# A change to a kernel

A Trainium2 kernel in raw Bass. Each change is traced through the code before it is run; then its result is given, and at the end why.

## The inputs

From the reference program:

~~~python
D_MODEL = 1024
BATCH = 1
SEQ = 256
DEPTH = 1
MEM_LEN = 256
MEM_HEADS = 4
MEM_HEAD_DIM = D_MODEL // MEM_HEADS
A_HEADS = 8
A_HEAD_DIM = 64
A_WIDTH = A_HEADS * A_HEAD_DIM
MOBA_BLOCK = 256
MOBA_TOPK = 3
B_HEADS = 4
B_QK_DIM = 64
B_V_DIM = 2 * B_QK_DIM
B_QK_WIDTH = B_HEADS * 2 * B_QK_DIM
B_WIDTH = B_HEADS * B_V_DIM
MIX_WIDTH = A_WIDTH + B_WIDTH
IN_WIDTH = 3 * A_WIDTH + 2 * B_QK_WIDTH + B_WIDTH
IN_SPLITS = [A_WIDTH, 2 * A_WIDTH, 3 * A_WIDTH, 3 * A_WIDTH + B_QK_WIDTH, 3 * A_WIDTH + 2 * B_QK_WIDTH]
N_ATT_HEADS = A_HEADS + B_HEADS
REL_BUCKETS = 32
REL_MAX_DIST = 128
D_FF = -(-8 * D_MODEL // (3 * 256)) * 256
Q_BLOCK = 128
EPS = 1e-6
NEG_INF = -1e30
DEPTH_2 = 2
HEAD_DIM = 64
ATTN_Q_HEADS = 8
ATTN_KV_HEADS = 2
ATTN_GROUP = ATTN_Q_HEADS // ATTN_KV_HEADS
WINDOW = 128
ATTN_BLOCK = 128
ROPE_THETA = 10000.0
ATTN_WIDTH = ATTN_Q_HEADS * HEAD_DIM
KV_WIDTH = ATTN_KV_HEADS * HEAD_DIM
CONV_WIDTH = D_MODEL // 2
SHORT_CONV_K = 3
GLA_HEADS = 4
def setup_inputs(seed=0):
    out = dict(first_inputs(seed))
    for name, value in second_inputs(seed + 1).items():
        if name != "x":
            out[name + "_2"] = value
    return out
def setup_inputs(seed=0):
    import zlib
    import numpy as np
    out = dict(_drawn_inputs(seed))
    spreads = {}
    factors = {'moba_out_g': 3.037,
     'diff_subln_g': 3.437,
     'cross_norm_g': 8.0,
     'mem_norm_g': 8.0,
     'ffn_norm_g': 3.022,
     'ffn_conv_b_2': 3.083,
     'ple_norm_2': 5.677,
     'hy_q_norm_2': 8.0,
     'hy_k_norm_2': 8.0,
     'gla_gate_bias_2': 2.961,
     'gla_o_norm_2': 3.019,
     'hy_sinks_2': 6.493}
    for name, (base, spread) in spreads.items():
        noise = np.random.default_rng([zlib.crc32(name.encode()), seed]).standard_normal(out[name].shape)
        drawn = base * np.exp(spread * noise) if base else spread * noise
        out[name] = __import__('jax').numpy.asarray(drawn.astype(out[name].dtype))
    for name, factor in factors.items():
        out[name] = (out[name] * factor).astype(out[name].dtype)
    return out
~~~

## The kernel

This version passes the check below. Parts that the changes do not touch are left out, as marked.

~~~python
from contextlib import ExitStack
import math
import numpy as np
import concourse.bass as bass
from concourse import mybir
F32 = mybir.dt.float32
F32R = mybir.dt.float32r
I32 = mybir.dt.int32
U8 = mybir.dt.uint8
ALU = mybir.AluOpType
ACT = mybir.ActivationFunctionType
AX_X = mybir.AxisListType.X
P = 128
T = 256
TT = T // P
DM = 1024
KT = DM // P
FF = 2816
FT = FF // P
U = 3
CHUNK = 16 * P
AHEAD = 2
EPS = 1e-6
# ... lines 24 to 31 left out
C_IDENT, C_ONES, C_HALF, C_ROT, C_SWAP, C_WIN, C_FREQ = 0, 128, 256, 384, 512, 640, 896
# ... lines 33 to 41 left out
N_PARAM = _n
CONV_COL = N_PARAM
N_CONV = 2 * 3 * 2 * FT
CONVB_COL = CONV_COL + N_CONV
# ... lines 46 to 50 left out
W_IN_Q = 6
FIRST, COUNT, FIRST_OUT = {}, {}, {}
# ... lines 53 to 58 left out
class Counts:
    def __init__(self, engine):
        self.engine, self.taken, self.sent = engine, {}, {}
        self.per_turn = {}
    def next(self, sem, events=1):
        self.taken[sem] = self.taken.get(sem, 0) + events
        return self.taken[sem]
    def one(self, sem):
        self.sent[sem] = self.sent.get(sem, 0) + 1
        return 1
# ... lines 69 to 97 left out
def program(nc, io, out):
    with ExitStack() as stack:
        place = {"at": (nc.sbuf_base + 31) // 32 * 32}
        def at(name, offset, shape, dtype=F32):
            return nc.alloc_sbuf_tensor_at(name, [P] + shape, dtype, offset=offset)
        def sb(name, shape, dtype=F32, size=None):
            offset = place["at"]
            nbytes = int(np.prod(shape)) * (1 if dtype == U8 else 4) if size is None else size
            place["at"] = offset + (nbytes + 31) // 32 * 32
            return at(name, offset, shape, dtype)
        raw = sb("raw", [U, CHUNK])
        w_hi = sb("w_hi", [U, CHUNK], F32R)
# ... lines 110 to 115 stand in the diff
        sq_sum = sb("sq_sum", [2 * T])
        mean_sq = sb("mean_sq", [2 * T])
        rough = sb("rough", [2 * T])
        newton = sb("newton", [2 * T])
        rstd = sb("rstd", [T])
        rstd_mem = sb("rstd_mem", [T])
        rstd_tok = sb("rstd_tok", [TT])
        rstd_mem_tok = sb("rstd_mem_tok", [TT])
# ... lines 124 to 139 left out
        ones = const[:, C_ONES:C_ONES + P]
# ... lines 141 to 145 left out
        H = place["at"]
        H_SIZE = 52 * 1024
        TR = H + H_SIZE
        assert TR + 20 * 1024 <= nc.sbuf_usable_end, (TR + 20 * 1024, nc.sbuf_usable_end)
        KB = 1024
        qkv = at("qkv", H, [20, T])
        v_tok = at("v_tok", H + 24 * KB, [TT, DM])
        scores = at("scores", H + 32 * KB, [8, 3 * P])
        probs_t = at("probs_t", H + 44 * KB, [4, 512])
        att_a = at("att_a", H, [4, T])
        mem_v = at("mem_v", H + 16 * KB, [TT, DM])
        att_b = at("att_b", H + 12 * KB, [4, T])
        bias_tab = at("bias_tab", TR, [ATT_HEADS, 2 * P])
        mem_k = at("mem_k", TR + 12 * KB, [KT, T])
# ... lines 160 to 165 left out
        q_mem = at("q_mem", H + 24 * KB, [KT, T])
        C = (at("c_hi", H + 32 * KB, [KT, T], F32R), at("c_lo", H + 44 * KB, [KT, T], F32R))
        scores_mem = at("scores_mem", H + 32 * KB, [8, T])
# ... lines 169 to 172 left out
        up_z = at("up_z", TR + 3 * KB, [U, T])
        gate_act = at("gate_act", TR + 6 * KB, [U, T])
        hid = at("hid", TR + 9 * KB, [U, T])
# ... lines 176 to 181 stand in the diff
        p_hi = at("p_hi", H + 46 * KB, [2, T], F32R)
        p_lo = at("p_lo", H + 48 * KB, [2, T], F32R)
        ple_z = at("ple_z", TR, [2, 2, T])
# ... lines 185 to 187 left out
        hy_v = at("hy_v", H + 18 * KB, [TT, P])
# ... lines 189 to 219 left out
        D = [stack.enter_context(nc.psum_tensor(f"d{i}", [P, 512], F32)) for i in range(5)]
        STAT = 4
        bias_dram = nc.dram_tensor("bias_dram", (SKEW, ATT_HEADS * N_DIST), F32, kind="Internal").ap()
        def sem(name):
            return stack.enter_context(nc.semaphore(name))
        loaded = [sem(f"loaded{i}") for i in range(U)]
        hi_done, lo_done = sem("hi_done"), sem("lo_done")
        first_half_loaded, first_half_hi, first_half_lo = sem("first_half_loaded"), sem("first_half_hi"), sem("first_half_lo")
        chunk_done, evicted = sem("chunk_done"), sem("evicted")
        full_dve, full_act = sem("full_dve"), sem("full_act")
        drained_dve, drained_act = sem("drained_dve"), sem("drained_act")
        x_ready, x_gated = sem("x_ready"), sem("x_gated")
        x_hi_done, x_split = sem("x_hi_done"), sem("x_split")
        sq_done, sq_total, sq_for_pe = sem("sq_done"), sem("sq_total"), sem("sq_for_pe")
        mean_done, rough_done = sem("mean_done"), sem("rough_done")
        max_done, exp_done, probs_done = sem("max_done"), sem("exp_done"), sem("probs_done")
        mixed_ready = sem("mixed_ready")
        lam_dots_done, lam_exp_done = sem("lam_dots_done"), sem("lam_exp_done")
        gate_done, act_done, tap_done, conv_done = sem("gate_done"), sem("act_done"), sem("tap_done"), sem("conv_done")
        hid_done, hid_hi_done, hid_split = sem("hid_done"), sem("hid_hi_done"), sem("hid_split")
        p_hi_done, p_split = sem("p_hi_done"), sem("p_split")
        angles_done, rope_done, qk_gained, qk_rotated, sink_done = (
            sem(s) for s in ("angles_done", "rope_done", "qk_gained", "qk_rotated", "sink_done"))
        lr_full, lr_hi_done, lr_split, o_squared = sem("lr_full"), sem("lr_hi_done"), sem("lr_split"), sem("o_squared")
        lr_ready, logit_done, soft_done, decay_done, expo_done, level_ready, gla_scores_done, silu_done = (
            sem(s) for s in ("lr_ready", "logit_done", "soft_done", "decay_done", "expo_done", "level_ready",
                             "gla_scores_done", "silu_done"))
        got_x = [sem(f"got_x{i}") for i in range(KT // 2)]
        got_const, got_par, got_conv, got_mem, got_bias, got_small, got_rope, got_p, got_gla = (sem(s) for s in (
            "got_const", "got_par", "got_conv", "got_mem", "got_bias", "got_small", "got_rope", "got_p", "got_gla"))
        bias_stored, masked_row, out_stored = sem("bias_stored"), sem("masked_row"), sem("out_stored")
        cleared = sem("cleared")
        act_own, dve_own, pool_own = sem("act_own"), sem("dve_own"), sem("pool_own")
# ... lines 253 to 259 left out
        def over(ap, n):
            return ap.unsqueeze(1).broadcast_to([P, n, ap.shape[-1]])
        def along(ap, n):
            return ap.unsqueeze(2).broadcast_to([P, ap.shape[-1], n])
        def flat(ap):
            return ap.rearrange("p a t -> p (a t)")
        def tile_at(ap, j):
            return flat(ap)[:, bass.ds(j * T, T)]
        def as_tiles(ap, width=T):
            return ap.rearrange("p (f t) -> p f t", t=width)
        def pair_at(ap, j):
            return as_tiles(flat(ap)[:, bass.ds(j * 2 * T, 2 * T)])
        def right_halves(ap, n):
            return ap.rearrange("p (b x t) -> p b x t", x=2, t=n)[:, :, 1, :]
        def maps_of(b, t):
            return range(b % 2 + 4 * (b // 2), 4 * (b // 2) + (4 if t else 8), 2)
# ... lines 276 to 281 stand in the diff
        @block.sync
        def _(sp):
            count = Counts(sp)
            def load(c, slot):
                if reused(c):
                    sp.wait_ge(lo_done, c - (U - 1))
                sp.dma_start(raw[:, slot, :], io["weights"][bass.ds(c, 1)].rearrange("o p c -> p (o c)")).then_inc(loaded[slot], 16)
            def stream(first, last):
                count.each(last - first, lambda i, im: load(i + first, (im + first) % U))
            sp.dma_start(par[:, 0:N_PARAM], io["par"][:, 0:N_PARAM]).then_inc(got_par, 16)
            for i in range(KT // 2):
                sp.dma_start(x[:, 2 * i:2 * i + 2, :], io["x_t"][:, 2 * i:2 * i + 2, :]).then_inc(got_x[i], 16)
# ... lines 294 to 301 stand in the diff
            lambdas = io["diff_lambda"].rearrange("l a b -> (l a b)").partition_broadcast(P)
            sp.dma_start(lam_in[:].rearrange("p a b -> p (a b)"), lambdas).then_inc(got_small, 16)
            sp.dma_start(sinks[:], io["hy_sinks_2"].rearrange("l h -> (l h)").partition_broadcast(P)).then_inc(got_small, 16)
            sp.dma_start(mem_t[:], io["mem_t"]).then_inc(got_mem, 16)
            for c in range(3, 6):
                load(c, c % U)
            sp.wait_ge(drained_act, 1)
            copies = bias_rows[0:ATT_HEADS, :].unsqueeze(1).broadcast_to([ATT_HEADS, SKEW, N_DIST])
            sp.dma_start(bias_dram.rearrange("s (h c) -> h s c", h=ATT_HEADS), copies).then_inc(bias_stored, 16)
            load(6, 6 % U)
# ... lines 312 to 317 left out
            sp.dma_start(par[:, CONV_COL:N_PCOLS], io["par"][:, CONV_COL:N_PCOLS]).then_inc(got_conv, 16)
# ... lines 319 to 333 left out
        def _(pe):
# ... lines 335 to 337 left out
            def acquire(b):
                if b in free_at:
                    pe.wait_ge(*free_at[b])
            def fill(b, last, full, drained):
                if last is not None:
                    last.then_inc(full, 1)
                due[drained] = due.get(drained, 0) + 1
                free_at[b] = (drained, due[drained])
                return free_at[b]
            def mm(out, lhsT, rhs, start=True, stop=True):
                return pe.matmul(out, lhsT, rhs, start=start, stop=stop, skip_group_check=True)
            def turn(out, src, n=P):
                return pe.transpose(out, src, ident[0:n, 0:n])
# ... lines 351 to 385 left out
            def turn_scale(scale, evictions):
                pe.wait_ge(evicted, evictions)
                acquire(STAT)
                for t in range(TT):
                    last = turn(D[STAT][:, t * P:(t + 1) * P], scale[:, t * P:(t + 1) * P])
                fill(STAT, last, full_dve, drained_dve)
# ... lines 392 to 411 left out
            def norm_sum(squares=SQUARES, bank=STAT):
                pe.wait_ge(sq_total, count.next(sq_total))
                acquire(bank)
                fill(bank, mm(D[bank][:, 0:T], ones, squares[0][:, 0:T]), full_dve, mean_done)
            def outputs(name, moving):
                def body(j, jm):
                    early = isinstance(j, int)
                    chunk(name, j, jm, moving, fresh=early and j == 0)
                    if early and j == 1:
                        norm_sum()
                count.each(COUNT[name], body)
            for j in range(W_IN_Q):
                if j < 4:
                    chunk("w_in", j, j % U, A, fresh=j == 0)
                else:
                    chunk_tokens("w_in", j, j % U, A)
                if j == 1:
                    pe.wait_ge(got_const, 16)
                    norm_sum()
                    pe.wait_ge(got_small, count.next(got_small, 16 * 4))
                    pe.wait_ge(masked_row, count.next(masked_row))
                    by_distance = mm(D[0][0:ATT_HEADS, 0:N_DIST], table[0:N_BUCKETS + 1, :], onehot[0:N_BUCKETS + 1, :])
                    fill(0, by_distance, full_act, drained_act)
# ... lines 435 to 466 stand in the diff
            def whole_place(h):
                return D[2 + h // 2][:, (h % 2) * T:(h % 2 + 1) * T]
            chunk("w_in", W_IN_Q, W_IN_Q % U, A)
# ... lines 470 to 487 stand in the diff
            chunk_tokens("w_in", 10, 1, A)
            chunk_tokens("w_in", 11, 2, A)
            chunk("w_ck", 0, 0, B, fresh=True)
            pe.wait_ge(evicted, COUNT["w_in"])
            pe.wait_ge(probs_done, count.next(probs_done, 2))
            weigh_values(4, lambda t, h: v_tok[:, t, 512 + h * P:512 + (h + 1) * P], whole_place, 2, scores, probs_t)
            chunk("w_ck", 1, 1, B)
            for b in range(2):
                pe.wait_ge(sq_for_pe, count.next(sq_for_pe))
                acquire(b)
                for f in range(2):
                    last = mm(D[b][:, f * T:(f + 1) * T], ones, sq[:, b, f * T:(f + 1) * T])
# ... lines 500 to 517 stand in the diff
            turned = {}
            for step in range(5):
                if step < 4:
                    acquire(step % 2)
                    for s in range(2):
                        for t in range(TT):
                            last = turn(D[step % 2][:, s * T + t * P:s * T + (t + 1) * P], scores_mem[:, t * 4 + step, s * P:(s + 1) * P])
                    turned[step] = fill(step % 2, last, full_act, drained_act)
                if step >= 1:
                    h = step - 1
                    b = 2 + h % 2
                    pe.wait_ge(*turned[h])
                    pe.wait_ge(evicted, FIRST_OUT["w_cv"] + h + 1)
# ... lines 531 to 535 left out
                    last.then_inc(full_act, 1)
# ... lines 537 to 552 left out
            for i in range(3):
                pe.wait_ge(sq_for_pe, count.next(sq_for_pe))
# ... lines 555 to 675 left out
        def _(act):
            count = Counts(act)
            count.per_turn = {s: 16 for s in loaded}
            def fn(out, in_, func=ACT.Copy, **kw):
                return act.activation(out, in_, func, **kw)
            def split_hi(c, slot):
# ... lines 682 to 686 left out
                fn(w_hi[:, slot, :], raw[:, slot, :]).then_inc(hi_done, 1)
            def ahead(name, j, jm):
                split_hi(j + (FIRST[name] + AHEAD), (FIRST[name] + jm + AHEAD) % U)
# ... lines 690 to 693 left out
            def hi_parts(moving, first, src, gains=None):
                for f in range(len(src)):
                    scale = {} if gains is None else {"scale": gains[f]}
                    fn(moving[0][:, first + f, :], src[f], **scale).then_inc(x_hi_done, 1)
# ... lines 698 to 700 left out
            def squares(i, src, to=SQUARES, gain=None):
# ... lines 702 to 707 left out
                last.then_inc(sq_done, 1)
# ... lines 709 to 712 left out
            def opening(name):
                ahead(name, 0, 0)
                ahead(name, 1, 1)
                rough_rstd()
            def rough_rstd(width=T, m=mean_sq, r=rough, preload=True):
                if preload:
                    act.preload_act_table(ACT.Abs_reciprocal_sqrt)
                act.wait_ge(mean_done, count.next(mean_done))
                fn(r[:, 0:width], m[:, 0:width], ACT.Abs_reciprocal_sqrt).then_inc(rough_done, 1)
            def exps(s, t, maps, cols):
                act.wait_ge(max_done, count.next(max_done))
                for m in range(maps):
                    last = fn(s[:, m, cols], s[:, m, cols], ACT.Exp, bias=neg_max[:, t, m:m + 1], accum_out=row_sum[:, t, m:m + 1])
                last.then_inc(exp_done, 1)
            def from_bank(out, in_):
# ... lines 728 to 741 stand in the diff
                return after
            def residual(name, moving, gain, g0=0):
                for j in range(COUNT[name]):
                    ahead(name, j, j % U)
                    act.wait_ge(evicted, out_count(name, j))
                    prep_pair(moving, gain, g0, x, j)
            act.wait_ge(got_par, 16)
            for i in range(KT // 2):
                act.wait_ge(got_x[i], 16)
                hi_parts(A, 2 * i, [x[:, 2 * i + f, :] for f in range(2)], [pcol("mix_norm_g", 2 * i + f) for f in range(2)])
                if i == 0:
                    act.wait_ge(first_half_loaded, 16)
                    fn(w_hi[:, 0, 0:CHUNK // 2], raw[:, 0, 0:CHUNK // 2]).then_inc(first_half_hi, 1)
                if i == 1:
                    act.wait_ge(loaded[0], count.next(loaded[0], 16))
                    fn(w_hi[:, 0, CHUNK // 2:CHUNK], raw[:, 0, CHUNK // 2:CHUNK]).then_inc(hi_done, 1)
# ... lines 758 to 760 left out
            for j in range(1, W_IN_Q):
                if j > 1:
                    ahead("w_in", j, j % U)
                if j == 1:
                    from_bank(bias_rows[0:ATT_HEADS, :], D[0][0:ATT_HEADS, 0:N_DIST])
                    act.wait_ge(lam_dots_done, count.next(lam_dots_done))
                    fn(lam_exp[:], lam_dot[:], ACT.Exp).then_inc(lam_exp_done, 1)
                if j == 3:
                    act.wait_ge(got_mem, 16)
                    act.wait_ge(evicted, 1)
                    for i in range(KT // 2):
                        prep_pair(B, "mem_norm_g", 0, mem_t, i)
            ahead("w_in", W_IN_Q, W_IN_Q % U)
# ... lines 774 to 786 stand in the diff
            ahead("w_ck", 0, 0)
            act.wait_ge(chunk_done, COUNT["w_in"])
            act.wait_ge(mixed_ready, count.next(mixed_ready))
            hi_parts(A, 0, [att_a[:, f, :] for f in range(4)], [pcol("moba_out_g", f) for f in range(4)])
            ahead("w_ck", 1, 1)
            rough_rstd(2 * T)
            rough_rstd(2 * T, sq[:, 0, :], sq[:, 1, :], preload=False)
            ahead("w_ck", 2, 2)
            for b in range(2):
                act.wait_ge(mixed_ready, count.next(mixed_ready))
                hi_parts(A, 4 + 2 * b, [att_b[:, 2 * b + f, :] for f in range(2)], [subln_g[:, 0:1]] * 2)
            ahead("w_ck", 3, 0)
            residual("w_out", C, "cross_norm_g")
            opening("w_cq")
            for j in range(2, COUNT["w_cq"]):
                ahead("w_cq", j, j % U)
# ... lines 803 to 805 left out
            for step in range(5):
                if step < 4:
                    from_bank(probs_t[:, step, :], D[step % 2][:])
                if step >= 1:
                    h = step - 1
                    act.wait_ge(full_act, count.next(full_act))
                    hi_parts(A, 2 * h, [D[2 + h % 2][:, d * T:(d + 1) * T] for d in range(2)])
            residual("w_co", B, "ffn_norm_g")
            def hidden_hi(j, jm, ring):
                act.wait_ge(hid_done, count.next(hid_done))
                fn(tile_at(hid_hi, j), ring[:, jm % U, :]).then_inc(hid_hi_done, 1)
# ... lines 817 to 819 left out
            def gated_body(j, jm):
# ... lines 821 to 826 left out
                fn(gate_act[:, jm, :], gate_z[:, jm, :], ACT.Silu).then_inc(act_done, 1)
# ... lines 828 to 841 left out
            fn(cos_t[:], rope_r[:, 1, :], ACT.Sin).then_inc(rope_done, 1)
            hy_ahead(2)
            for i in range(3):
                act.wait_ge(evicted, out_count("hy_in", i))
                tiles = slice(2 * i, min(2 * i + 2, 5))
                fn(flat(hy_rot[:, tiles, :]), flat(hy[:, tiles, :]), ACT.Square).then_inc(sq_for_pe, 1)
# ... lines 848 to 854 left out
            for t, cols in ((1, slice(P, 3 * P)), (0, slice(0, P))):
                act.wait_ge(max_done, count.next(max_done))
                fn(hy_sink[:, t, :], hy_sink[:, t, :], ACT.Exp).then_inc(sink_done, 1)
# ... lines 858 to 863 left out
            for i in range(2):
                act.wait_ge(mixed_ready, count.next(mixed_ready))
# ... lines 866 to 868 left out
            def conv_ffn(layer, moving, ple_moving):
                name = f"up{layer}"
                def column(base, tap, f, j):
                    return par[:, bass.ds(j + (base + ((layer - 1) * tap[1] + tap[0]) * 2 * FT + f * FT), 1)]
                def gelu(j, jm):
                    act.wait_ge(conv_done, count.next(conv_done))
                    fn(conv_gelu[:, jm % U, :], conv_out[:, jm % U, 0, :], ACT.Gelu).then_inc(act_done, 1)
                def body(j, jm):
                    early = isinstance(j, int)
                    if early and j == 0:
                        opening(name)
                    elif not early or j > 1:
# ... lines 881 to 888 stand in the diff
                    if not early or j >= 1:
                        gelu(j - 1, jm + 2)
# ... lines 891 to 897 left out
                fn(flat(p_hi), flat(p_in)).then_inc(p_hi_done, 1)
# ... lines 899 to 901 left out
                for j in range(COUNT[f"gate{layer}"]):
# ... lines 903 to 905 left out
                    act.wait_ge(evicted, out_count(f"gate{layer}", j))
                    fn(flat(ple_sig[:, j % 2, :, :]), flat(ple_z[:, j % 2, :, :]), ACT.Sigmoid).then_inc(act_done, 1)
                    if 0 < j < 3:
                        ahead(f"gate{layer}", j, j % U)
                    if layer == 1 and j == 1:
                        act.wait_ge(got_gla, count.next(got_gla, 16 * 3))
                        fn(flat(gla_wlr_hi), flat(gla_wlr)).then_inc(lr_hi_done, 1)
# ... lines 913 to 919 left out
            def decays(i):
                act.wait_ge(decay_done, count.next(decay_done))
                e = flat((gla_e, gla_z)[i % 2])
                fn(e, e, ACT.Exp, scale=1.0 / 16.0).then_inc(expo_done, 1)
# ... lines 924 to 928 left out
            fn(flat(gla_e), flat(gla_e), ACT.Exp).then_inc(act_own, count.one(act_own))
            act.wait_ge(act_own, count.sent[act_own])
            fn(flat(gla_e), flat(gla_e), ACT.Ln, bias=ones[:, 0:1]).then_inc(soft_done, 1)
# ... lines 932 to 961 left out
        def _(dve):
            count = Counts(dve)
            def mul(out, a, b):
                return dve.tensor_tensor(out, a, b, ALU.mult)
            def add(out, a, b):
                return dve.tensor_tensor(out, a, b, ALU.add)
            def sub(out, a, b):
                return dve.tensor_tensor(out, a, b, ALU.subtract)
            def fused(out, a, scalar, b, op0, op1):
                return dve.scalar_tensor_tensor(out, a, scalar, b, op0, op1)
# ... lines 972 to 977 left out
            def ahead(name, j, jm):
                split_lo(j + (FIRST[name] + AHEAD), (FIRST[name] + jm + AHEAD) % U)
# ... lines 980 to 995 left out
            def mean(bank, features, width=T, m=mean_sq):
                dve.wait_ge(full_dve, count.next(full_dve))
                dve.tensor_scalar(m[:, 0:width], D[bank][:, 0:width], 1.0 / features, EPS, ALU.mult, ALU.add).then_inc(mean_done, count.one(mean_done))
            def refine(to, width=T, m=mean_sq, r=rough):
                dve.wait_ge(rough_done, count.next(rough_done))
                m, r, n = m[:, 0:width], r[:, 0:width], newton[:, 0:width]
                dve.wait_ge(mean_done, count.sent[mean_done])
                fused(n, m, -0.5, r, ALU.mult, ALU.mult).then_inc(dve_own, count.one(dve_own))
                dve.wait_ge(dve_own, count.sent[dve_own])
                mul(n, n, r).then_inc(dve_own, count.one(dve_own))
                dve.wait_ge(dve_own, count.sent[dve_own])
                fused(to[:, 0:width], n, 1.5, r, ALU.add, ALU.mult).then_inc(dve_own, count.one(dve_own))
                dve.wait_ge(dve_own, count.sent[dve_own])
            def token_norm(to=rstd):
                mean(STAT, DM)
                refine(to)
# ... lines 1012 to 1025 left out
            def evict(name, j, jm, to, scale=rstd, split=True):
                mul(to, bank_of(name, j, jm), over(scale[:], 2)).then_inc(evicted, count.one(evicted))
                if split:
                    ahead(name, j, jm)
# ... lines 1030 to 1035 left out
            def residual(name, moving, gain, g0=0):
                for j in range(COUNT[name]):
                    pair = x[:, 2 * j:2 * j + 2, :]
# ... lines 1039 to 1046 left out
            for i in range(KT // 2):
                dve.wait_ge(got_x[i], 16)
                prep_pair(A, "mix_norm_g", 0, x, i)
                if i == 0:
                    dve.wait_ge(first_half_hi, 1)
                    half = slice(0, CHUNK // 2)
                    sub(w_lo[:, 0, half], raw[:, 0, half], w_hi[:, 0, half].bitcast(F32)).then_inc(first_half_lo, 1)
# ... lines 1054 to 1058 left out
            def evict_tokens(name, j, to, scale, split=True):
                mul(to, bank_of(name, j, j % U), along(scale[:], 2 * P)).then_inc(evicted, count.one(evicted))
                if split:
                    ahead(name, j, j % U)
            def turned_scale(to):
                dve.wait_ge(full_dve, count.next(full_dve))
                dve.tensor_copy(to[:], D[STAT][:, 0:T:P]).then_inc(drained_dve, count.one(drained_dve))
                dve.wait_ge(drained_dve, count.sent[drained_dve])
            def first_chunk(j):
                if j == 0:
                    opening("w_in")
                if j in (4, 5):
                    evict_tokens("w_in", j, v_tok[:, :, (j - 4) * 2 * P:(j - 3) * 2 * P], rstd_tok)
                else:
                    evict("w_in", j, j % U, pair_at(qkv, j), split=j > 1)
            for j in range(W_IN_Q):
                first_chunk(j)
                if j == 1:
                    dve.wait_ge(got_small, count.next(got_small, 16 * 4))
                    mul(lam_mul[:], lam_in[:, 0::2, :], lam_in[:, 1::2, :]).then_inc(dve_own, count.one(dve_own))
                    dve.wait_ge(dve_own, count.sent[dve_own])
                    dve.tensor_reduce(lam_dot[:], lam_mul[:], AX_X, ALU.add).then_inc(lam_dots_done, 1)
                    dve.tensor_scalar(subln_g[:], pcol("diff_subln_g"), 1.0 - LAMBDA_INIT, None, ALU.mult).then_inc(dve_own, count.one(dve_own))
                if j == 2:
                    dve.wait_ge(lam_exp_done, count.next(lam_exp_done))
                    fused(neg_lam[:], lam_exp[:, 1:2], LAMBDA_INIT, lam_exp[:, 0:1], ALU.subtract, ALU.subtract).then_inc(dve_own, count.one(dve_own))
                if j == 2:
                    turned_scale(rstd_tok)
                if j == 3:
                    dve.wait_ge(got_mem, 16)
                    dve.wait_ge(bias_stored, 16)
# ... lines 1090 to 1096 stand in the diff
                for t, cols in ((1, TILE1), (0, TILE0)):
                    for b in range(4 if t else 2):
                        maps = maps_of(b, t)
                        dve.wait_ge(full_dve, count.next(full_dve))
                        fused(s[:, maps.start:maps.stop:2, cols], as_tiles(D[b][:], (t + 1) * P), QK_SCALE,
# ... lines 1102 to 1132 stand in the diff
                dve.tensor_scalar(second, second, neg_lam[:, 0:1], None, ALU.mult).then_inc(dve_own, count.one(dve_own))
                dve.wait_ge(dve_own, count.sent[dve_own])
                normalise(scores, t, cols, width).then_inc(dve_own, count.one(dve_own))
# ... lines 1136 to 1145 stand in the diff
            mean(0, P, 2 * T)
            mean(1, P, 2 * T, sq[:, 0, :])
            for b, (m, r) in enumerate(((mean_sq, rough), (sq[:, 0, :], sq[:, 1, :]))):
# ... lines 1149 to 1165 stand in the diff
            dve.wait_ge(exp_done, count.next(exp_done))
            dve.reciprocal(row_rec[:, 0, :], row_sum[:, 0, :]).then_inc(dve_own, count.one(dve_own))
            dve.wait_ge(dve_own, count.sent[dve_own])
            normalise(scores_mem, 0, slice(0, T), T).then_inc(probs_done, 1)
# ... lines 1170 to 1179 left out
            def down(layer, moving, gain, g0=0, between=None, first=0):
# ... lines 1181 to 1186 left out
                for b in range(4):
                    if b < 3:
                        dve.wait_ge(full_dve, count.next(full_dve))
                    else:
                        dve.wait_ge(chunk_done, FIRST[name] + COUNT[name])
                    pair = x[:, 2 * b:2 * b + 2, :]
                    add(pair, pair, as_tiles(D[b][:])).then_inc(x_ready, count.one(x_ready))
# ... lines 1194 to 1321 left out
            dve.wait_ge(evicted, count.sent[evicted])
            mul(hy_conv_in[:, :, 2:2 + T], hy[:, 10:14, :], hy[:, 14:18, :]).then_inc(dve_own, count.one(dve_own))
            dve.wait_ge(dve_own, count.sent[dve_own])
            for tap in range(3):
                for f in range(4):
                    w = pcol("hy_conv_w_2", tap * 4 + f)
                    src = hy_conv_in[:, f, tap:tap + T]
                    if tap == 0:
                        dve.tensor_scalar(hy_conv[:, f, :], src, w, None, ALU.mult).then_inc(dve_own, count.one(dve_own))
                    else:
                        fused(hy_conv[:, f, :], src, w, hy_conv[:, f, :], ALU.mult, ALU.add).then_inc(dve_own, count.one(dve_own))
# ... lines 1333 to 1335 left out
            for i in range(2):
                tiles = hy_conv[:, 2 * i:2 * i + 2, :]
                mul(tiles, tiles, hy[:, 6 + 2 * i:8 + 2 * i, :]).then_inc(mixed_ready, count.one(mixed_ready))
                if i == 0:
                    lo_parts(B, 2, [hy_att[:, 2 + f, :] for f in range(2)])
            dve.wait_ge(mixed_ready, count.sent[mixed_ready])
            lo_parts(B, 4, [hy_conv[:, f, :] for f in range(4)])
            ahead("hy_in", 8, 8 % U)
            for f in range(KT):
                fused(x[:, f, :], x[:, f, :], pcol("final_norm_g", f), rstd[:], ALU.mult, ALU.mult).then_inc(dve_own, count.one(dve_own))
            dve.wait_ge(dve_own, count.sent[dve_own])
            residual("hy_out", A, "ffn_norm_2")
            def conv_ffn(layer, ple_moving):
                name = f"up{layer}"
                def tap_column(tap, f, j):
                    return par[:, bass.ds(j + (CONV_COL + ((layer - 1) * 3 + tap) * 2 * FT + f * FT), 1)]
                def taps(j, jm):
                    m = jm % U
                    dve.wait_ge(tap_done, count.next(tap_done))
                    dve.wait_ge(evicted, j + (FIRST_OUT[name] + 1))
                    for f in range(2):
# ... lines 1357 to 1372 stand in the diff
                    if early and j == 0:
                        opening(name)
                    mul(conv_in[:, jm, :, 2:2 + T], bank_of(name, j, jm), over(rstd[:], 2)).then_inc(evicted, count.one(evicted))
# ... lines 1376 to 1383 left out
                dve.memset(conv_in[:, :, :, 0:2], 0.0).then_inc(dve_own, count.one(dve_own))
# ... lines 1385 to 1395 left out
                sub(flat(p_lo), flat(p_in), flat(p_hi).bitcast(F32)).then_inc(p_split, 1)
# ... lines 1397 to 1399 left out
                def finish(j):
                    dve.wait_ge(act_done, count.next(act_done))
                    m, pair = ple_mul[:, j % 2, :, :], x[:, 2 * j:2 * j + 2, :]
                    mul(m, ple_sig[:, j % 2, :, :], as_tiles(D[j][:])).then_inc(drained_dve, count.one(drained_dve))
                    dve.wait_ge(drained_dve, count.sent[drained_dve])
                    add(pair, pair, m).then_inc(x_gated, count.one(x_gated))
# ... lines 1406 to 1531 left out
            def scale_head(h):
                scale = (mean_sq[:], sq[:, 0, :])[h // 2][:, (h % 2) * T:(h % 2 + 1) * T]
# ... lines 1534 to 1642 left out
~~~

## The check

Each version is built for the chip and then run in the instruction-level simulator with its race detector on. The run must end, and the outputs must be finite and agree with the reference within bounds. A version can fail by a data race, a semaphore race, a deadlock, NaN or inf, wrong values, a read of memory that it has not written, or a refusal by the build. The simulator fills memory that was never written with NaN and refuses most reads of bytes that still belong to an earlier tile. The race detector takes semaphore waits and drains, with what follows from them, as order. Queue order serves between TensorE's matmuls and transposes, except in the row-tile case below; on another engine it does not order a compute instruction's write after an earlier compute instruction's read, whatever the distance. It also counts as data races, when nothing orders them, two engines on one PSUM bank and 32-partition quadrant, reads included; two matmuls from different row tiles of one tiling mode into one bank and quadrant; and two Pool instructions in which different Q7 cores both read or both write the same 16 partitions, the cores being counted from each operand's start partition. A wait on an engine's compute instruction covers its earlier compute instructions. Most reads of SBUF or PSUM bytes last written under another tensor's name are refused, padding included.

## Change 1, to the kernel above

~~~diff
--- before.py
+++ after.py
@@ -110,6 +110,7 @@
         w_lo = sb("w_lo", [U, CHUNK], F32R)
         x = sb("x", [KT, T])
         a_hi, a_lo = sb("a_hi", [KT, T], F32R), sb("a_lo", [KT, T], F32R)
+        B_AT = place["at"]
         b_hi, b_lo = sb("b_hi", [KT, T], F32R), sb("b_lo", [KT, T], F32R)
         A, B = (a_hi, a_lo), (b_hi, b_lo)
         sq = sb("sq", [2, 2 * T])
@@ -176,6 +177,7 @@
         CONV_T = 2 + T
         conv_in = at("conv_in", TR, [U, 2, CONV_T])
         conv_out = at("conv_out", TR + 6208, [U, 2, T])
+        conv_tap = at("conv_tap", B_AT, [U, 2, T])
         conv_gelu = at("conv_gelu", TR + 6208 + 6 * KB, [U, T])
         conv_hid = at("conv_hid", TR + 6208 + 9 * KB, [U, T])
         p_in = at("p_in", H + 44 * KB, [2, T])
@@ -276,6 +278,7 @@
         restart = flat(gla_w[0])
         def head_squares(b):
             return sq[:, b, :] if b < 2 else flat(gla_w[1])[:, (b - 2) * 2 * T:(b - 1) * 2 * T]
+        TURN_BANKS = (0, 1, STAT)
         SQUARES = [sq_sum[:], sq[:, 0, :], sq[:, 1, :], newton[:]]
         GAIN_SQUARES = [gain_sq[:, i, :] for i in range(KT // 2)]
         block = stack.enter_context(nc.Block())
@@ -294,8 +297,8 @@
                 if i < 2:
                     half = slice(i * CHUNK // 2, (i + 1) * CHUNK // 2)
                     sp.dma_start(raw[:, 0, half], io["weights"][0][:, half]).then_inc((first_half_loaded, loaded[0])[i], 16)
+            load(1, 1)
             sp.dma_start(const[:], io["const"]).then_inc(got_const, 16)
-            load(1, 1)
             load(2, 2)
             sp.dma_start(onehot[0:N_BUCKETS + 1, :], io["onehot"]).then_inc(got_small, 16)
             sp.dma_start(table[0:N_BUCKETS, :], io["rel_bias_table"]).then_inc(got_small, 16)
@@ -435,32 +438,39 @@
                 if j == 2:
                     turn_scale(rstd, 1)
             def score_tiles(q, key, q0, t):
-                keys = (t + 1) * P
-                for b in range(4 if t else 2):
-                    acquire(b)
-                    for i, m in enumerate(maps_of(b, t)):
-                        half = slice((m % 2) * 64, (m % 2) * 64 + 64)
-                        last = mm(D[b][:, i * keys:(i + 1) * keys], q[half, q0 + m // 2, t * P:(t + 1) * P], key(m)[half, 0:keys])
-                    fill(b, last, full_dve, drained_dve)
+                keys, per_bank = (t + 1) * P, 2 if t else 4
+                for pair in range(0, 4 if t else 2, 2):
+                    for b in (pair, pair + 1):
+                        acquire(b)
+                    for i in range(per_bank):
+                        for b in (pair, pair + 1):
+                            m = maps_of(b, t)[i]
+                            half = slice((m % 2) * 64, (m % 2) * 64 + 64)
+                            last = mm(D[b][:, i * keys:(i + 1) * keys], q[half, q0 + m // 2, t * P:(t + 1) * P], key(m)[half, 0:keys])
+                            if i == per_bank - 1:
+                                fill(b, last, full_dve, drained_dve)
             def weigh_values(heads, values, place_of, per_bank, probs, probs_t):
                 turned = {}
-                for step in range(heads + 1):
-                    if step < heads:
-                        b = step % 2
-                        acquire(b)
-                        for i in range(3):
-                            last = turn(D[b][:, i * P:(i + 1) * P], probs[:, step, i * P:(i + 1) * P])
-                        turned[step] = fill(b, last, full_act, drained_act)
+                for step in range(heads // 2 + 1):
+                    if step < heads // 2:
+                        for h in (2 * step, 2 * step + 1):
+                            b = TURN_BANKS[h % 3]
+                            acquire(b)
+                            for i in range(3):
+                                last = turn(D[b][:, i * P:(i + 1) * P], probs[:, h, i * P:(i + 1) * P])
+                            turned[h] = fill(b, last, full_act, drained_act)
                     if step >= 1:
-                        h = step - 1
-                        b = 2 + h // per_bank
-                        to = place_of(h)
-                        pe.wait_ge(*turned[h])
-                        if h % per_bank == 0:
+                        pair = (2 * step - 2, 2 * step - 1)
+                        b = 2 + pair[0] // per_bank
+                        for h in pair:
+                            pe.wait_ge(*turned[h])
+                        if pair[0] % per_bank == 0:
                             acquire(b)
-                        mm(to, values(0, h), probs_t[:, h % 4, 0:T], True, False)
-                        last = mm(to[:, P:T], values(1, h), probs_t[:, h % 4, T:3 * P], False, True)
-                        if h % per_bank == per_bank - 1:
+                        for h in pair:
+                            mm(place_of(h), values(0, h), probs_t[:, h % 4, 0:T], per_bank == 4 or h == pair[0], False)
+                        for h in pair:
+                            last = mm(place_of(h)[:, P:T], values(1, h), probs_t[:, h % 4, T:3 * P], False, True)
+                        if pair[1] % per_bank == per_bank - 1:
                             fill(b, last, full_act, drained_act)
             def half_place(h):
                 return D[2 + h // 4][(h % 2) * 64:(h % 2) * 64 + 64, (h // 2 % 2) * T:(h // 2 % 2 + 1) * T]
@@ -470,18 +480,15 @@
             pe.wait_ge(evicted, W_IN_Q)
             score_tiles(qkv, lambda m: qkv[:, 4 + m // 2, :], 0, 1)
             score_tiles(qkv, lambda m: qkv[:, 4 + m // 2, :], 0, 0)
-            norm_sum()
             for j in (7, 8):
                 chunk("w_in", j, j % U, A)
-            turn_scale(rstd_mem, W_IN_Q + 2)
             pe.wait_ge(probs_done, count.next(probs_done))
             weigh_values(8, lambda t, h: v_tok[:, t, h * 64:(h + 1) * 64], half_place, 4, scores, probs_t)
             chunk("w_in", 9, 0, A)
-            pe.wait_ge(sq_for_pe, count.next(sq_for_pe, 2))
+            pe.wait_ge(sq_total, count.next(sq_total, 2))
             acquire(STAT)
-            for f in range(4):
-                last = mm(D[STAT][:, 0:T], ones, sq[:, f // 2, (f % 2) * T:(f % 2 + 1) * T], f == 0, f == 3)
-            fill(STAT, last, full_dve, mean_done)
+            mm(D[STAT][:, 0:T], ones, sq[:, 0, 0:T])
+            fill(STAT, mm(D[STAT][:, T:2 * T], ones, sq_sum[:, 0:T]), full_dve, mean_done)
             pe.wait_ge(evicted, 10)
             score_tiles(qkv, lambda m: qkv[:, 16 + m // 2, :], 12, 1)
             score_tiles(qkv, lambda m: qkv[:, 16 + m // 2, :], 12, 0)
@@ -500,18 +507,18 @@
                 fill(b, last, full_dve, mean_done)
             chunk("w_ck", 2, 2, B)
             chunk("w_ck", 3, 0, B)
+            turn_scale(rstd_mem, FIRST_OUT["w_ck"] + 1)
             for j in range(COUNT["w_out"]):
                 chunk("w_out", j, j % U, A, fresh=j == 0)
             outputs("w_cq", C)
-            pe.wait_ge(evicted, FIRST_OUT["w_cq"] + COUNT["w_cq"])
-            for b in range(4):
-                acquire(b)
-                for i in range(2):
-                    t, h = (2 * b + i) // 4, (2 * b + i) % 4
+            for h in range(4):
+                pe.wait_ge(evicted, FIRST_OUT["w_cq"] + h + 1)
+                acquire(h)
+                for t in range(TT):
                     for d in range(2):
-                        last = mm(D[b][:, i * T:(i + 1) * T], q_mem[:, 2 * h + d, t * P:(t + 1) * P], mem_k[:, 2 * h + d, :],
+                        last = mm(D[h][:, t * T:(t + 1) * T], q_mem[:, 2 * h + d, t * P:(t + 1) * P], mem_k[:, 2 * h + d, :],
                                   d == 0, d == 1)
-                fill(b, last, full_dve, drained_dve)
+                fill(h, last, full_dve, drained_dve)
             for j in range(COUNT["w_cv"]):
                 chunk_tokens("w_cv", j, j % U, B)
             pe.wait_ge(probs_done, count.next(probs_done))
@@ -728,14 +735,21 @@
                 act.wait_ge(full_act, count.next(full_act))
                 fn(out, in_).then_inc(drained_act, count.one(drained_act))
             def weigh_values(heads, per_bank, probs_t, att, after):
-                for step in range(heads + 1):
-                    if step < heads:
-                        from_bank(probs_t[:, step % 4, 0:3 * P], D[step % 2][:, 0:3 * P])
-                    if step >= 1 and (step - 1) % per_bank == per_bank - 1:
-                        i = (step - 1) // per_bank
+                held = None
+                for step in range(heads // 2 + 1):
+                    if step < heads // 2:
+                        for h in (2 * step, 2 * step + 1):
+                            from_bank(probs_t[:, h % 4, 0:3 * P], D[TURN_BANKS[h % 3]][:, 0:3 * P])
+                    if held is not None:
+                        act.wait_ge(drained_act, held[1])
+                        after(held[0])
+                        held = None
+                    if step >= 1 and (2 * step - 1) % per_bank == per_bank - 1:
+                        i = (2 * step - 1) // per_bank
                         from_bank(flat(att[:, 2 * i:2 * i + 2, :]), D[2 + i][:])
-                        act.wait_ge(drained_act, count.sent[drained_act])
-                        after(i)
+                        held = (i, count.sent[drained_act])
+                act.wait_ge(drained_act, held[1])
+                after(held[0])
             def square_of(att):
                 def after(i):
                     fn(sq[:, i, :], flat(att[:, 2 * i:2 * i + 2, :]), ACT.Square).then_inc(sq_for_pe, 1)
@@ -774,13 +788,12 @@
             exps(scores, 1, 8, slice(P, 3 * P))
             exps(scores, 0, 8, slice(0, P))
             ahead("w_in", 7, 1)
-            rough_rstd()
             weigh_values(8, 4, probs_t, att_a, square_of(att_a))
             ahead("w_in", 8, 2)
             ahead("w_in", 9, 0)
-            rough_rstd()
+            rough_rstd(2 * T)
+            ahead("w_in", 10, 1)
             exps(scores, 1, 8, slice(P, 3 * P))
-            ahead("w_in", 10, 1)
             exps(scores, 0, 8, slice(0, P))
             ahead("w_in", 11, 2)
             weigh_values(4, 2, probs_t, att_b, square_of(att_b))
@@ -881,8 +894,10 @@
                         ahead(name, j, jm)
                     act.wait_ge(evicted, out_count(name, j))
                     for f in range(2):
-                        last = fn(conv_out[:, jm, f, :], conv_in[:, jm, f, 2:2 + T], ACT.Identity,
-                                  scale=column(CONV_COL, (2, 3), f, j), bias=column(CONVB_COL, (0, 1), f, j))
+                        fn(conv_out[:, jm, f, :], conv_in[:, jm, f, 2:2 + T], ACT.Identity,
+                           scale=column(CONV_COL, (2, 3), f, j), bias=column(CONVB_COL, (0, 1), f, j))
+                    for f in range(2):
+                        last = fn(conv_tap[:, jm, f, :], conv_in[:, jm, f, 0:T], scale=column(CONV_COL, (0, 3), f, j))
                     last.then_inc(tap_done, 1)
                     if not early or j >= 2:
                         hidden_hi(j - 2, jm + 1, conv_hid)
@@ -1090,7 +1105,7 @@
                 if j in (3, 4):
                     for i in range(2):
                         prep_pair(B, "mem_norm_g", 0, mem_t, 2 * (j - 3) + i)
-                if j == 5:
+                if j == 4:
                     add_squares(0, KT // 2)
                     halve_squares()
             def score_tiles(s, bias):
@@ -1102,31 +1117,44 @@
                                         bias(maps, slice(0 if t else P, 2 * P)), ALU.mult, ALU.add).then_inc(drained_dve, count.one(drained_dve))
                     dve.wait_ge(drained_dve, count.sent[drained_dve])
                     yield t, cols
-            def mem_keys(j):
-                evict("w_ck", j, j % U, pair_at(mem_k, j), rstd_mem)
+            def mem_keys(j, split=True):
+                evict("w_ck", j, j % U, pair_at(mem_k, j), rstd_mem, split=split)
             def mem_values(j):
                 evict_tokens("w_cv", j, mem_v[:, :, j * 2 * P:(j + 1) * 2 * P], rstd_mem_tok)
             def reciprocals(t):
                 dve.wait_ge(exp_done, count.next(exp_done))
                 dve.reciprocal(row_rec[:, t, :], row_sum[:, t, :]).then_inc(dve_own, count.one(dve_own))
                 dve.wait_ge(dve_own, count.sent[dve_own])
-            first_chunk(W_IN_Q)
+            evict("w_in", W_IN_Q, W_IN_Q % U, pair_at(qkv, W_IN_Q), split=False)
             dve.wait_ge(got_bias, 16 * P // SKEW)
             for t, cols in score_tiles(scores, lambda maps, c: bias_tab[:, maps.start:maps.stop:2, c]):
                 negate_max(scores, t, cols)
+                if t == 1:
+                    ahead("w_in", W_IN_Q, W_IN_Q % U)
             reciprocals(1)
             normalise(scores, 1, TILE1, 2 * P).then_inc(dve_own, count.one(dve_own))
+            evict("w_in", 7, 1, pair_at(qkv, 7), split=False)
             reciprocals(0)
             normalise(scores, 0, TILE0, P).then_inc(probs_done, 1)
-            token_norm(rstd_mem)
-            first_chunk(7)
-            first_chunk(8)
-            turned_scale(rstd_mem_tok)
-            first_chunk(9)
-            mean(STAT, 4 * P)
+            ahead("w_in", 7, 1)
+            evict("w_in", 8, 2, pair_at(qkv, 8), split=False)
+            dve.wait_ge(sq_for_pe, count.next(sq_for_pe, 2))
+            add(sq[:, 0, :], sq[:, 0, :], sq[:, 1, :]).then_inc(dve_own, count.one(dve_own))
+            dve.wait_ge(dve_own, count.sent[dve_own])
+            add(sq[:, 0, 0:T], sq[:, 0, 0:T], sq[:, 0, T:2 * T]).then_inc(sq_total, 1)
+            ahead("w_in", 8, 2)
+            evict("w_in", 9, 0, pair_at(qkv, 9), split=False)
+            dve.wait_ge(full_dve, count.next(full_dve))
+            dve.tensor_scalar(mean_sq[:, 0:T], D[STAT][:, 0:T], 1.0 / (4 * P), EPS, ALU.mult, ALU.add).then_inc(dve_own, count.one(dve_own))
+            dve.tensor_scalar(mean_sq[:, T:2 * T], D[STAT][:, T:2 * T], 1.0 / DM, EPS, ALU.mult, ALU.add).then_inc(mean_done, count.one(mean_done))
             for t, cols in score_tiles(scores, lambda maps, c: bias_tab[:, 8 + maps.start // 2:8 + maps.stop // 2, c]):
                 negate_max(scores, t, cols)
-            evict_tokens("w_in", 10, v_tok[:, :, 4 * P:6 * P], rstd_tok, split=False)
+                if t == 1:
+                    ahead("w_in", 9, 0)
+                    ahead("w_in", 10, 1)
+            refine(mean_sq, 2 * T)
+            dve.tensor_copy(rstd_mem[:], mean_sq[:, T:2 * T]).then_inc(dve_own, count.one(dve_own))
+            mul(att_a[:], att_a[:], over(mean_sq[:, 0:T], 4)).then_inc(mixed_ready, count.one(mixed_ready))
             for t, cols, width in ((1, TILE1, 2 * P), (0, TILE0, P)):
                 reciprocals(t)
                 second = row_rec[:, t, 1::2]
@@ -1136,10 +1164,8 @@
                 dve.wait_ge(dve_own, count.sent[dve_own])
                 add(scores[:, 0:4, cols], scores[:, 0::2, cols], scores[:, 1::2, cols]).then_inc(probs_done, 1)
                 if t == 1:
-                    ahead("w_in", 10, 1)
+                    evict_tokens("w_in", 10, v_tok[:, :, 4 * P:6 * P], rstd_tok, split=False)
             evict_tokens("w_in", 11, v_tok[:, :, 6 * P:8 * P], rstd_tok)
-            refine(mean_sq)
-            mul(att_a[:], att_a[:], over(mean_sq[:, 0:T], 4)).then_inc(mixed_ready, count.one(mixed_ready))
             mem_keys(0)
             lo_parts(A, 0, [att_a[:, f, :] for f in range(4)], [pcol("moba_out_g", f) for f in range(4)])
             mem_keys(1)
@@ -1149,17 +1175,20 @@
                 refine(m, 2 * T, m, r)
                 tiles = att_b[:, 2 * b:2 * b + 2, :]
                 mul(tiles, tiles, as_tiles(m[:, 0:2 * T])).then_inc(mixed_ready, count.one(mixed_ready))
-            mem_keys(2)
+                if b == 0:
+                    ahead("w_ck", 2, 2)
+            mem_keys(2, split=False)
             dve.wait_ge(mixed_ready, count.sent[mixed_ready])
             lo_parts(A, 4, [att_b[:, f, :] for f in range(4)], [subln_g[:, 0:1]] * 4)
             mem_keys(3)
+            turned_scale(rstd_mem_tok)
             residual("w_out", C, "cross_norm_g")
             opening("w_cq")
             for j in range(COUNT["w_cq"]):
                 evict("w_cq", j, j % U, pair_at(q_mem, j), split=j > 1)
             for b in range(4):
                 dve.wait_ge(full_dve, count.next(full_dve))
-                dve.tensor_scalar(scores_mem[:, 2 * b:2 * b + 2, :], as_tiles(D[b][:]), 0.0625, None, ALU.mult).then_inc(drained_dve, count.one(drained_dve))
+                dve.tensor_scalar(scores_mem[:, b:8:4, :], as_tiles(D[b][:]), 0.0625, None, ALU.mult).then_inc(drained_dve, count.one(drained_dve))
             dve.wait_ge(drained_dve, count.sent[drained_dve])
             negate_max(scores_mem, 0, slice(0, T))
             mem_values(0)
@@ -1357,16 +1386,9 @@
                         o = conv_out[:, m, f, :]
                         fused(o, conv_in[:, m, f, 1:1 + T], tap_column(1, f, j), o, ALU.mult, ALU.add).then_inc(dve_own, count.one(dve_own))
                     dve.wait_ge(dve_own, count.sent[dve_own])
-                    for f in range(2):
-                        o = conv_out[:, m, f, :]
-                        last = fused(o, conv_in[:, m, f, 0:T], tap_column(0, f, j), o, ALU.mult, ALU.add)
-                        if f == 0:
-                            last.then_inc(conv_done, 1)
-                        else:
-                            last.then_inc(dve_own, count.one(dve_own))
+                    add(conv_out[:, m, :, :], conv_out[:, m, :, :], conv_tap[:, m, :, :]).then_inc(conv_done, 1)
                 def conv_hidden(j, jm):
                     dve.wait_ge(act_done, count.next(act_done))
-                    dve.wait_ge(dve_own, count.sent[dve_own])
                     mul(conv_hid[:, jm % U, :], conv_gelu[:, jm % U, :], conv_out[:, jm % U, 1, :]).then_inc(hid_done, count.one(hid_done))
                 def body(j, jm):
                     early = isinstance(j, int)
~~~

### Trace

**Step 1. Hunks in order.**
- `B_AT`, `conv_tap` at `B_AT`, [3,2,256] F32 = 6 KiB over the 8 KiB of `b_hi`.
- `TURN_BANKS = (0, 1, STAT)`, `D[STAT]` joins the turns.
- SP: `load(1, 1)` moves ahead of the `const` load.
- PE `score_tiles`: two banks interleaved. PE `weigh_values`: heads in pairs, three turn banks, new start flags.
- PE mid-section: `norm_sum()` and the `rstd_mem` turn removed; the wait on `sq_for_pe` by 2 becomes `sq_total` by 2; STAT gets two sums.
- PE: `turn_scale(rstd_mem, ...)` after `w_ck`; memory scores one head per bank.
- ACT `weigh_values`: paired, `after` held back. ACT: one `rough_rstd(2 * T)` replaces two, `ahead` 10 earlier.
- ACT conv: tap 0 goes to `conv_tap`.
- DVE: squares at j == 4, splits deferred, evictions moved, new wait on `sq_for_pe` by 2, two `sq` adds, joint refine, `rstd_mem` copy.
- DVE: `scores_mem[:, b:8:4, :]`; conv `add`, with `conv_done` on it.

**Step 2. conv_tap.** Does a reader outrun its writer? ACT writes both halves of `conv_tap[:, jm]`, then `last.then_inc(tap_done, 1)`; DVE `taps` waits `tap_done` before the `add`. Slot reuse: trip j+3 on ACT follows `gelu(j + 1)`, whose `conv_done` wait covers the DVE add of trip j. Columns 0:2 of `conv_in` come from the DVE memset, earlier than the `evicted` increment that ACT waits on. The removed `dve_own` wait in `conv_hidden` is replaced by `act_done`, which follows `conv_done`, now on the whole add. Layer 1's `moving` appears to be A (`residual("hy_out", A, "ffn_norm_2")`); layer 2's moving operand is in left-out lines, so nothing is concluded about it.

**Step 3. score_tiles on PE.** For t=1, `maps_of` gives b0: 0,2; b1: 1,3; b2: 4,6; b3: 5,7. For t=0, b0: 0,2,4,6 and b1: 1,3,5,7. `per_bank` of 2 and 4 matches. The row half is m % 2 = b % 2, so each bank sees a single row tile, and the two interleaved row tiles go to different banks. Fills come as b0, b1, which is the order DVE consumes `full_dve`.

**Step 4. weigh_values, 8 heads.** PE fill order on `drained_act`: heads 0,1 (1,2), 2,3 (3,4), 4,5 (5,6), bank 2 (7), 6,7 (8,9), bank 3 (10). ACT: step 0 heads 0,1; step 1 heads 2,3; step 2 heads 4,5 then `D[2]` (7); step 3 heads 6,7 (8,9), then `after(0)`; step 4 `D[3]` (10), then `after(1)`. They agree. Overwriting `probs_t` slot 0 with head 4 waits for turn 4, issued after the weighing of heads 0 and 1; the Trainium skill's TensorE page has matmuls complete in program order.

For 4 heads: turns 1 to 4, bank 2 (5), bank 3 (6); ACT has the same order.

Flags: with `per_bank == 4` the pair lies in different quadrants, so both may start. With 2, head 1's first matmul has start False in columns T:2T; head 0's start cleared the bank's bits, so it overwrites. This is the first idiom of the skill's PSUM page, so the sums are right.

**Step 5. STAT and its counts.** `pe.wait_ge(sq_total, count.next(sq_total, 2))` needs two increments: `halve_squares()`, now at j == 4, presumably gives one (its body is left out), the DVE add on `sq[:, 0, 0:T]` the other. One PE fill on `mean_done`, one DVE increment, one ACT `rough_rstd(2 * T)`, one `refine(mean_sq, 2 * T)`. `rough`, `newton` and `mean_sq` are all [2T]. Consistent.

**Step 6. Deadlock between splits.** PE chunk 8 needs its low split: DVE does `ahead("w_in", W_IN_Q, ...)` after the t=1 maxima, and ACT did the high part before the exps. DVE's split of chunk 12 at t == 1 needs ACT's `ahead("w_in", 10, 1)`, now before the exps, so it does not hang on `max_done`. DVE's wait on `sq_for_pe` at 2 follows `probs_done`, `ahead` 7 and the eviction of chunk 8, all that the PE needs for the first weighing. No cycle is visible.

**Step 7. sq_for_pe on PE.** Each engine has its own `Counts`, and `next` returns that engine's running total. ACT's `square_of(att_a)` still does `.then_inc(sq_for_pe, 1)` twice: the semaphore reaches 2. `square_of(att_b)` brings it to 3 and 4. Before the change PE took 2 with `count.next(sq_for_pe, 2)`, so the later loop waited for 3 and 4. That line is removed from PE; the DVE's new `count.next(sq_for_pe, 2)` advances DVE's own table. So the loop

`for b in range(2): pe.wait_ge(sq_for_pe, count.next(sq_for_pe))`

now waits for 1 and 2. No printed PE line before it takes this semaphore. PE already waited on `sq_total`, which DVE raised after seeing 2, so both waits are met long before.

**Step 8. Does anything else order the read?** After the waits PE reads `sq[:, b, f * T:(f + 1) * T]`; ACT's `after(0)` writes `sq[:, 0, :]` after draining bank 2. Candidates for b = 0:
- `pe.wait_ge(*turned[h])` covers ACT's copies for heads 2 and 3, which ACT issues before `after(0)`.
- `chunk("w_ck", 1, 1, B)` needs the split of chunk 13. ACT's high part is `ahead("w_in", 11, 2)`, before its `weigh_values`; DVE's low part comes with `evict_tokens("w_in", 11, ...)`, which waits on no square.
- `acquire(0)` waits at most for head 3's copy or an eviction. `mem_keys(0)` evicts before any DVE instruction that depends on ACT's later `hi_parts`.

None reaches the Square of `att_b`. For b = 1 an eviction by `mem_keys(1)`, after `lo_parts`, might give order, depending on the bank map, which is left out. For b = 0 the printed lines give none. ACT's write and TensorE's read of `sq[:, 0, :]` are unordered. The later `for i in range(3)` loop on `sq_for_pe` is likewise two counts short.

**Step 9. Remaining places.** Memory scores: head h needs q tiles 2h and 2h+1, evicted as pair h; `b:8:4` gives rows h and h+4, matching `t * 4 + step`. `turned_scale(rstd_mem_tok)` follows `mem_keys(3)`, and PE's `turn_scale` waits for the first `w_ck` eviction, after the `rstd_mem` copy. `mem_keys(2, split=False)` is paired with `ahead("w_ck", 2, 2)`; ACT's high part precedes its `mixed_ready` wait.

**Step 10. Weighing.** The one fault found is the PE's stale `sq_for_pe` target: two short, with nothing else holding the read of `sq[:, 0, :]` after ACT's Square. Values could also come out stale, but the detector judges order and should meet the unordered pair first. The semaphore only rises, from one engine, so a hang or a semaphore race is less likely. The forecast is a data race on `sq`.

Verdict before the run: it fails with a data race (chance of passing: 6 in 100).

### Result

The version failed with a data race.

~~~text
RaceCondition: Single-core race (core 0)
READ(sq_57) without proper synchronization with prior op WRITE(sq_57) which is Activation instruction #93, but this READ is only synchronized with Activation instructions through #91.
Prior Instruction I-7397 : ACT Activation wait:S[drained_act]>=16 out=[dt.float32@sq_57_set:[[1024, 128], [1, 512]]] in=[dt.float32@att_b_87_set:[[1024, 128], [1, 512]], 0, 1, 0] func=ActivationFunctionType.Square  update:S[sq_for_pe]++1
Current Instruction I-1299 :  PE Matmult wait:S[drained_act]>=15 out=[dt.float32@d0_set:[[512, 128], [1, 256]]] in=[dt.float32@sq_57_set:[[1024, 128], [1, 256]], dt.float32@const_66_set+128:[[897, 128], [1, 128]]] start_tensor_calc=True stop_tensor_calc=True tile_size=(128, 128) tile_position=(0, 0) 
~~~

## Trying a fix

Steps 7 and 8 found this fault. PE instruction I-1299 reads `sq_57` while synchronized only through Activation #91; the Square I-7397 is #93. The loop's targets are 1 and 2, so a repair can have PE take the first two `sq_for_pe` counts again, restoring 3 and 4.

~~~diff
--- before.py
+++ after.py
@@ -486,4 +486,5 @@
             weigh_values(8, lambda t, h: v_tok[:, t, h * 64:(h + 1) * 64], half_place, 4, scores, probs_t)
             chunk("w_in", 9, 0, A)
+            pe.wait_ge(sq_for_pe, count.next(sq_for_pe, 2))
             pe.wait_ge(sq_total, count.next(sq_total, 2))
             acquire(STAT)
~~~

PE's later targets become 3 and 4, raised by the Squares of `att_b`, and the `range(3)` loop moves up by two as well. The added wait for 2 cannot hang on its own: DVE waits for the same two before raising `sq_total`. The remaining risk is a second fault, most likely `conv_tap` over `b_hi` in a layer whose moving operand is not printed, or one in the moved evictions. Chance of passing: 80 in 100.

The patched version passed the check.

The run confirms the shifted count as the fault and shows none behind it; the patched version was not run on a chip. The patch cures: the targets 3 and 4 name the right Squares. The added wait itself orders nothing new, since DVE waits for the same two counts before it raises the last `sq_total` that PE needs. Nothing of the change is given up. The `range(3)` loop is mended by the same line.

## Why change 1 failed

The deciding rule comes from the code: a semaphore's count is cumulative, and `Counts` keeps a separate running total for each engine, so a count taken by DVE does not advance PE's targets. Before the change, `pe.wait_ge(sq_for_pe, count.next(sq_for_pe, 2))` on PE took the `att_a` squares and so made every later PE target right.

On a chip (not run), the architecture page of the Trainium skill says engines synchronise only through semaphores and calls unsynced access a real hazard, so PE could sum stale squares.

The trace in hindsight. Steps 7 and 8 decided it, and both hold. The result settles step 8's doubt for the pair the message names: nothing unprinted ordered that read. Whether `mem_keys(1)` orders b = 1 stays open. Steps 2, 5 and 8 leaned partly on left-out lines: layer 2's moving operand, the body of `halve_squares`, the bank map. The patched version keeps those parts, so they are sound there under the check.

To carry over. When a wait on a cumulative semaphore moves from one engine to another and each engine keeps its own running count, recompute every later wait target on the engine that lost it; or give the moved events their own semaphore.
